# Splitting the normalised keys into high and low parts before the transpose, on the ScalarE and GpSimd queues, with the semaphores and waits around the key and query path redone

A Trainium2 kernel in raw Bass, reviewed for correctness before it was run.

## The reference

~~~python
import math
import jax, jax.numpy as jnp
from jax import lax
import numpy as np
D_MODEL = 1024
BATCH = 1
SEQ = 2048
DEPTH = 1
CHUNK = 64
Q_BLOCK = 128
N_MIXERS = 3
D_FF = 4 * D_MODEL
EPS = 1e-6
A_HEADS = 8
A_HEAD_DIM = D_MODEL // (2 * A_HEADS)
A_V_DIM = 2 * A_HEAD_DIM
POOL_WINDOWS = (2, 4, 8, 16)
POOL_GROUP = D_MODEL // len(POOL_WINDOWS)
C_HEADS = 8
C_HEAD_DIM = D_MODEL // C_HEADS
C_KV_HEADS = 2
IDX_HEADS = 8
IDX_DIM = 64
TOPK_MAX = 256
C_SPLIT_SIZES = (C_HEADS * C_HEAD_DIM, C_KV_HEADS * C_HEAD_DIM, C_KV_HEADS * C_HEAD_DIM,
                 IDX_HEADS * IDX_DIM, IDX_DIM, IDX_HEADS)
C_IN = sum(C_SPLIT_SIZES)
kernel_name = "hybrid_diffattn_pool_dsa_trunk"
def _n_layers_of(mixer):
    return len([i for i in range(DEPTH) if i % N_MIXERS == mixer])
def rms_norm(x, g):
    xf = x.astype(jnp.float32)
    y = xf * lax.rsqrt(jnp.mean(xf * xf, axis=-1, keepdims=True) + EPS)
    return (y * g.astype(jnp.float32)).astype(x.dtype)
def diff_attention(h, w_in, q_g, k_g, lq1, lk1, lq2, lk2, sub_g, w_out, lambda_init):
    B, S, _ = h.shape
    H, Dh = A_HEADS, A_HEAD_DIM
    q, k, v = jnp.split(h @ w_in, 3, axis=-1)
    q = rms_norm(q.reshape(B, S, H, 2, Dh), q_g)
    k = rms_norm(k.reshape(B, S, H, 2, Dh), k_g)
    v = v.reshape(B, S, H, A_V_DIM)
    f32 = jnp.float32
    lam = (jnp.exp(jnp.sum(lq1.astype(f32) * lk1.astype(f32)))
           - jnp.exp(jnp.sum(lq2.astype(f32) * lk2.astype(f32))) + lambda_init)
    nb = S // Q_BLOCK
    qb = q.reshape(B, nb, Q_BLOCK, H, 2, Dh).transpose(1, 0, 2, 3, 4, 5)
    key_chunk = jnp.arange(S) // CHUNK
    scale = Dh ** -0.5
    def block(args):
        qi, bi = args
        q_chunk = (bi * Q_BLOCK + jnp.arange(Q_BLOCK)) // CHUNK
        mask = key_chunk[None, :] <= q_chunk[:, None]
        s = jnp.einsum('bqhmd,bshmd->bhmqs', qi, k).astype(f32) * scale
        s = jnp.where(mask, s, -jnp.inf)
        p = jax.nn.softmax(s, axis=-1)
        pd = (p[:, :, 0] - lam * p[:, :, 1]).astype(v.dtype)
        return jnp.einsum('bhqs,bshe->bqhe', pd, v)
    o = lax.map(block, (qb, jnp.arange(nb)))
    o = o.transpose(1, 0, 2, 3, 4).reshape(B, S, H, A_V_DIM)
    o = rms_norm(o, sub_g) * (1.0 - lambda_init)
    return o.reshape(B, S, H * A_V_DIM) @ w_out
def pool_mixer(h, w_group, scale):
    B, S, D = h.shape
    hf = h.astype(jnp.float32)
    cs = jnp.pad(jnp.cumsum(hf, axis=1), ((0, 0), (1, 0), (0, 0)))
    t = jnp.arange(S)
    outs = []
    for g, w in enumerate(POOL_WINDOWS):
        c = cs[:, :, g * POOL_GROUP:(g + 1) * POOL_GROUP]
        prev = jnp.pad(c, ((0, 0), (w - 1, 0), (0, 0)))[:, :S]
        count = jnp.minimum(t + 1, w).astype(jnp.float32)
        mean = (c[:, 1:] - prev) / count[None, :, None]
        outs.append(mean - hf[:, :, g * POOL_GROUP:(g + 1) * POOL_GROUP])
    pooled = jnp.stack(outs, axis=2).astype(h.dtype)
    y = jnp.einsum('bsgc,gce->bsge', pooled, w_group).reshape(B, S, D)
    return y * scale
def dsa_attention(h, w_in, q_g, k_g, w_out):
    B, S, _ = h.shape
    H, G, Dh = C_HEADS, C_KV_HEADS, C_HEAD_DIM
    R = H // G
    f32 = jnp.float32
    offsets = list(np.cumsum(C_SPLIT_SIZES)[:-1])
    q, k, v, iq, ik, iw = jnp.split(h @ w_in, offsets, axis=-1)
    q = rms_norm(q.reshape(B, S, G, R, Dh), q_g)
    k = rms_norm(k.reshape(B, S, G, Dh), k_g)
    v = v.reshape(B, S, G, Dh)
    iq = iq.reshape(B, S, IDX_HEADS, IDX_DIM)
    iw = iw * (IDX_HEADS ** -0.5)
    topk = min(TOPK_MAX, S // 4)
    nb = S // Q_BLOCK
    qb = q.reshape(B, nb, Q_BLOCK, G, R, Dh).transpose(1, 0, 2, 3, 4, 5)
    iqb = iq.reshape(B, nb, Q_BLOCK, IDX_HEADS, IDX_DIM).transpose(1, 0, 2, 3, 4)
    iwb = iw.reshape(B, nb, Q_BLOCK, IDX_HEADS).transpose(1, 0, 2, 3)
    key_chunk = jnp.arange(S) // CHUNK
    def block(args):
        qi, iqi, iwi, bi = args
        q_chunk = (bi * Q_BLOCK + jnp.arange(Q_BLOCK)) // CHUNK
        admissible = key_chunk[None, :] <= q_chunk[:, None]
        logits = jnp.einsum('bqhd,bsd->bqhs', iqi, ik).astype(f32) * (IDX_DIM ** -0.5)
        score = jnp.einsum('bqh,bqhs->bqs', iwi.astype(f32), jax.nn.relu(logits))
        score = jnp.where(admissible[None], score, -jnp.inf)
        _, idx = lax.top_k(score, topk)
        valid = (idx // CHUNK) <= q_chunk[None, :, None]
        k_sel = jax.vmap(lambda kk, ii: kk[ii])(k, idx)
        v_sel = jax.vmap(lambda vv, ii: vv[ii])(v, idx)
        s = jnp.einsum('bqgrd,bqjgd->bqgrj', qi, k_sel).astype(f32) * (Dh ** -0.5)
        s = jnp.where(valid[:, :, None, None, :], s, -jnp.inf)
        p = jax.nn.softmax(s, axis=-1).astype(v.dtype)
        return jnp.einsum('bqgrj,bqjgd->bqgrd', p, v_sel)
    o = lax.map(block, (qb, iqb, iwb, jnp.arange(nb)))
    o = o.transpose(1, 0, 2, 3, 4, 5).reshape(B, S, H * Dh)
    return o @ w_out
def setup_inputs(seed: int = 0) -> dict:
    key = jax.random.key(seed)
    ks = jax.random.split(key, 24)
    f32 = jnp.float32
    nA, nB, nC = _n_layers_of(0), _n_layers_of(1), _n_layers_of(2)
    def w(k, shape, fan_in, gain=1.0):
        return jax.random.normal(k, shape, f32) * (gain * fan_in ** -0.5)
    def g(k, shape):
        return 1.0 + 0.02 * jax.random.normal(k, shape, f32)
    def lam(k, shape):
        return 0.1 * jax.random.normal(k, shape, f32)
    return {
        "x": jax.random.normal(ks[0], (BATCH, SEQ, D_MODEL), f32),
        "norm1_g": g(ks[1], (DEPTH, D_MODEL)),
        "norm2_g": g(ks[2], (DEPTH, D_MODEL)),
        "a_w_in": w(ks[3], (nA, D_MODEL, 3 * D_MODEL), D_MODEL),
        "a_q_norm_g": g(ks[4], (nA, A_HEAD_DIM)),
        "a_k_norm_g": g(ks[5], (nA, A_HEAD_DIM)),
        "a_lambda_q1": lam(ks[6], (nA, A_HEAD_DIM)),
        "a_lambda_k1": lam(ks[7], (nA, A_HEAD_DIM)),
        "a_lambda_q2": lam(ks[8], (nA, A_HEAD_DIM)),
        "a_lambda_k2": lam(ks[9], (nA, A_HEAD_DIM)),
        "a_subln_g": g(ks[10], (nA, A_V_DIM)),
        "a_w_out": w(ks[11], (nA, A_HEADS * A_V_DIM, D_MODEL), A_HEADS * A_V_DIM, 0.5),
        "b_w_group": w(ks[12], (nB, len(POOL_WINDOWS), POOL_GROUP, POOL_GROUP), POOL_GROUP),
        "b_scale": g(ks[13], (nB, D_MODEL)),
        "c_w_in": w(ks[14], (nC, D_MODEL, C_IN), D_MODEL),
        "c_q_norm_g": g(ks[15], (nC, C_HEAD_DIM)),
        "c_k_norm_g": g(ks[16], (nC, C_HEAD_DIM)),
        "c_w_out": w(ks[17], (nC, C_HEADS * C_HEAD_DIM, D_MODEL), C_HEADS * C_HEAD_DIM, 0.5),
        "mlp_w1": w(ks[18], (DEPTH, D_MODEL, D_FF), D_MODEL),
        "mlp_w2": w(ks[19], (DEPTH, D_FF, D_MODEL), D_FF, 0.5),
    }
def reference(x, norm1_g, norm2_g, a_w_in, a_q_norm_g, a_k_norm_g, a_lambda_q1, a_lambda_k1,
              a_lambda_q2, a_lambda_k2, a_subln_g, a_w_out, b_w_group, b_scale, c_w_in,
              c_q_norm_g, c_k_norm_g, c_w_out, mlp_w1, mlp_w2):
    h = x
    for i in range(DEPTH):
        m, j = i % N_MIXERS, i // N_MIXERS
        u = rms_norm(h, norm1_g[i])
        if m == 0:
            lambda_init = 0.8 - 0.6 * math.exp(-0.3 * i)
            y = diff_attention(u, a_w_in[j], a_q_norm_g[j], a_k_norm_g[j], a_lambda_q1[j],
                               a_lambda_k1[j], a_lambda_q2[j], a_lambda_k2[j], a_subln_g[j],
                               a_w_out[j], lambda_init)
        elif m == 1:
            y = pool_mixer(u, b_w_group[j], b_scale[j])
        else:
            y = dsa_attention(u, c_w_in[j], c_q_norm_g[j], c_k_norm_g[j], c_w_out[j])
        h = h + y
        u = rms_norm(h, norm2_g[i])
        h = h + jnp.square(jax.nn.relu(u @ mlp_w1[i])) @ mlp_w2[i]
    return h
_drawn_inputs = setup_inputs
def setup_inputs(seed=0):
    import zlib
    import numpy as np
    out = dict(_drawn_inputs(seed))
    spreads = {}
    factors = {'norm1_g': 3.651,
     'norm2_g': 4.854,
     'a_q_norm_g': 7.743,
     'a_k_norm_g': 6.673,
     'a_lambda_q1': 5.427,
     'a_lambda_k2': 8.0,
     'a_subln_g': 6.43}
    for name, (base, spread) in spreads.items():
        noise = np.random.default_rng([zlib.crc32(name.encode()), seed]).standard_normal(out[name].shape)
        drawn = base * np.exp(spread * noise) if base else spread * noise
        out[name] = __import__('jax').numpy.asarray(drawn.astype(out[name].dtype))
    for name, factor in factors.items():
        out[name] = (out[name] * factor).astype(out[name].dtype)
    return out
~~~

## The kernel before

This version passed the check below.

Parts that the change does not touch are left out, as marked.

~~~python
from contextlib import ExitStack
from dataclasses import dataclass
import concourse.bass as bass
from concourse import mybir
F32 = mybir.dt.float32
F32R = mybir.dt.float32r
BF16 = mybir.dt.bfloat16
ACT = mybir.ActivationFunctionType
ALU = mybir.AluOpType
AX = mybir.AxisListType
P = 128
S, D, DFF = 2048, 1024, 4096
H, DH = 8, 64
HD = 2 * DH
NT = S // P
KT = D // P
HALF = KT // 2
BANK = 512
TPB = BANK // P
EPS = 1e-6
SCALE = DH ** -0.5
LAMBDA_INIT = 0.2
MASKED = -1e30
US = 4
BIG = 8
# ... lines 26 to 49 left out
GROUPS = sum(banks_of(t) for t in range(NT))
PIECES = sum(count_of(t) for t in range(NT))
WIDE = sum(count_of(t) for t in range(NT) if count_of(t) > 1)
# ... lines 53 to 79 left out
LAST_USERS = last_users()
def output_tile(h, j):
    return j - OUT0 if h == H - 1 else -2
def turn_order():
    order = [("qk", n) for n in range(NT - 1)]
    for a in range(H * NT):
# ... lines 86 to 91 left out
        if j >= BIG:
            order += qk + u + p + o
        else:
            order += p[:1] + p[1:2] + u + p[2:] + qk + o
    order += [("u", NT - OUT0 - 1, n) for n in range(2)]
    order += [("p", H * NT - 1, n) for n in range(banks_of(NT - 1))]
# ... lines 98 to 102 left out
TURNS = {what: i for i, what in enumerate(turn_order())}
TURN_LIST = list(TURNS)
CT = 8
CHUNKS = NT // CT
FT = 4
MADE = ("a11", "a12", "s3", "a22", "s2", "s4", "s1")
FACTORS = ("a11", "a12", "s2", "s1", "s3", "s4", "a22")
NP = len(FACTORS)
# ... lines 111 to 133 left out
STAGE, STAGED = stage_places()
def staged_through(t, place):
    return sum(STAGE[i // 2, o][0] == place for i in range(t + 1) for o in made_with(i))
def attention_engines(nc, ctx, x, norm1_g, w_in, q_g, k_g, lambdas, w_out, sub_g, norm2_g, o_dram, u_dram,
                      h_dram, u_ops, at, banks, mlp):
    def sb(name, shape, dt=F32):
        return ctx.enter_context(nc.sbuf_tensor(name, shape, dt))
    def sem(name):
        return ctx.enter_context(nc.semaphore(name))
    u_ring = at("u_ring", [P, US, 2, KT, P], F32R, 0)
    q_hi = at("q_hi", [P, 2, S], F32R, 64)
    q_lo = at("q_lo", [P, 2, S], F32R, 80)
    k_s = [at("k_s0", [P, 2, S], F32R, 32), at("k_s1", [P, 2, S], F32R, 96)]
    v_s = [at("v_s0", [P, NT, 2 * HD], F32R, 48), at("v_s1", [P, NT, 2 * HD], F32R, 112)]
    p_all = at("p_all", [P, 3, S], F32, 128)
    p1 = p_all[:, 2, :]
    pt_hi = at("pt_hi", [P, 2, BANK], F32R, 152)
    pt_lo = at("pt_lo", [P, 2, BANK], F32R, 156)
    w_raw = at("w_raw", [P, 4, 2, 3, HD], F32, 160)
    w_hi = at("w_hi", [P, KT, 3 * HD], F32R, 172)
    w_lo = at("w_lo", [P, KT, 3 * HD], F32R, 184)
    w_out_hi = at("w_out_hi", [P, KT, D], F32R, 0)
    w_out_lo = at("w_out_lo", [P, KT, D], F32R, 32)
    w_out_raw = at("w_out_raw", [P, KT, D], F32, 32)
    g2_row = at("g2_row", [P, D], F32, 160)
    o_in = at("o_in", [P, D], F32, 164)
    u2_nat = at("u2_nat", [P, D], F32, 168)
    xh = at("xh", [P, 2, D], F32, 172)
    ot_hi = at("ot_hi", [P, 2, D], F32R, 180)
    ot_lo = at("ot_lo", [P, 2, D], F32R, 188)
    rows = mlp.rows
    qkv = rows[:, 0:6 * HD].rearrange("p (a c) -> p a c", a=2)
    qk_sq = rows[:, 6 * HD:6 * HD + 4 * (DH + 1)].rearrange("p (g d) -> p g d", g=4)
    qk_var = sb("qk_var", [P, 4])
    qk_rs = sb("qk_rs", [P, 4])
    qk_nat = sb("qk_nat", [P, 4, 2, DH])
    ident = sb("ident", [P, P])
    mask_l = sb("mask_l", [P, P], BF16)
    mask_r = sb("mask_r", [P, DH], BF16)
    g_q_raw = sb("g_q_raw", [P, 1])
    g_q = sb("g_q", [P, 1])
    g_k_raw = sb("g_k_raw", [P, 1])
    lam_v = sb("lam_v", [P, 4, DH])
    lam_w = qkv[:, 0, 0:2 * DH].rearrange("p (a d) -> p a d", a=2)
    lam_s = sb("lam_s", [P, 2])
    lam_e = sb("lam_e", [P, 2])
    lam_d = sb("lam_d", [P, 1])
    neg_lam = sb("neg_lam", [P, 1])
    minus_half = sb("minus_half", [P, 4])
# ... lines 183 to 188 left out
    neg_c = sb("neg_c", [P, 2])
    o_tmp = sb("o_tmp", [P, 2, HD])
    o_sum = sb("o_sum", [P, 2, HD])
    o_ss = sb("o_ss", [P, 2])
    o_var = sb("o_var", [P, 2])
# ... lines 194 to 201 left out
    h_rs = sb("h_rs", [P, 2])
    full = rows[:, 0:D].rearrange("p (n c) -> p n c", n=2)
    sum_row = qk_nat.rearrange("p g a d -> p (g a d)")
    p_stage = at("p_stage", [P, 3, S], F32R, 128)
    y_stage = at("y_stage", [P, 5, D], F32R, 0)
    def stage(pair, o):
        place = STAGE[pair, o][0]
        if place < 8:
            cols = slice(place // 2 * BANK, (place // 2 + 1) * BANK)
            return (q_hi, q_lo)[place % 2][:, :, cols]
        if place < 11:
# ... lines 213 to 229 left out
    x_loaded = [sem("x_loaded0"), sem("x_loaded1")]
    x_squared, x_var_set, x_rs_set = sem("x_squared"), sem("x_var_set"), sem("x_rs_set")
    u_normed, u_turned = sem("u_normed"), sem("u_turned")
    u_hi_set, u_lo_set = sem("u_hi_set"), sem("u_lo_set")
    u_stored = [sem(f"u_stored{n}") for n in range(US)]
    u_loaded = [sem(f"u_loaded{n}") for n in range(US)]
    w_loaded = [sem(f"w_loaded{n}") for n in range(4)]
    w_hi_set, w_lo_set = sem("w_hi_set"), [sem(f"w_lo_set{n}") for n in range(4)]
    proj_half, qkv_kept = sem("proj_half"), sem("qkv_kept")
    qk_squared, qk_var_set, qk_rs_set = sem("qk_squared"), sem("qk_var_set"), sem("qk_rs_set")
    v_hi_set, v_lo_set, qk_normed, qk_turned = (
        sem("v_hi_set"), sem("v_lo_set"), sem("qk_normed"), sem("qk_turned"))
    q_hi_set, k_hi_set, q_lo_set, k_lo_set = (
        sem("q_hi_set"), sem("k_hi_set"), sem("q_lo_set"), sem("k_lo_set"))
    scored, piece_max, bias_set, exp_done = (
        sem("scored"), sem("piece_max"), sem("bias_set"), sem("exp_done"))
    mask_set = sem("mask_set")
    z_summed, z_inverted, c_set = sem("z_summed"), sem("z_inverted"), sem("c_set")
    combined = sem("combined")
    p_turned, pt_hi_set, pt_lo_set, pv_done = (
        sem("p_turned"), sem("pt_hi_set"), sem("pt_lo_set"), sem("pv_done"))
    o_low_set, o_summed, o_squared, o_var_set, o_rs_set, o_normed = (
        sem("o_low_set"), sem("o_summed"), sem("o_squared"), sem("o_var_set"),
        sem("o_rs_set"), sem("o_normed"))
    o_stored = [sem("o_stored0"), sem("o_stored1")]
    w_out_loaded = [sem("w_out_loaded0"), sem("w_out_loaded1")]
# ... lines 256 to 268 left out
    ALL = H * NT
    def load_weights(engine, hp, pieces):
        for n in pieces:
            if hp:
                engine.wait_ge(w_lo_set[n], hp)
            for s in range(3):
                engine.dma_start(w_raw[:, n, :, s, :],
                             w_view[:, 2 * n:2 * n + 2, s, hp * HD:(hp + 1) * HD])\
                  .then_inc(w_loaded[n], 16)
    def raw_piece(n):
        return w_raw[:, n].rearrange("p a s c -> p (a s c)")
    def w_piece(w, n):
        return w[:, 2 * n:2 * n + 2, :].rearrange("p a c -> p (a c)")
    def act_split_weights(act, hp, pieces):
        for n in pieces:
            if hp:
                act.wait_ge(proj_half, 2 * hp * NT - (1 if n < 2 else 0))
            act.wait_ge(w_loaded[n], (hp + 1) * 48)
            act.activation(w_piece(w_hi, n), raw_piece(n), ACT.Copy).then_inc(w_hi_set, 1)
    def low_weights(engine, hp, n):
        engine.wait_ge(w_hi_set, hp * 4 + n + 1)
        engine.tensor_tensor(w_piece(w_lo, n), raw_piece(n), w_piece(w_hi, n).bitcast(F32), ALU.subtract)\
            .then_inc(w_lo_set[n], 1)
    def pe_project(pe, n, half, quarters=(0, 1)):
        hp, j = split(n)
        if quarters[0] == 0:
            if half == 0 and n:
                pe.wait_ge(qkv_kept, n)
            if j == 0:
                for piece in (2 * half, 2 * half + 1):
                    pe.wait_ge(w_lo_set[piece], hp + 1)
            if hp == 0:
                pe.wait_ge(u_lo_set, n + 1)
            else:
                pe.wait_ge(u_loaded[n % US], 16 * ((n - NT) // US + 1))
        u = u_ring[:, n % US]
        for q in quarters:
            for kt in range(half * HALF + q * 2, half * HALF + q * 2 + 2):
                for part, w in ((0, w_hi), (0, w_lo), (1, w_hi)):
                    last = pe.matmul(proj[:, 0:3 * HD], u[:, part, kt, :], w[:, kt, :],
                                     start=(kt == 0 and part == 0 and w is w_hi),
                                     stop=(kt == KT - 1 and part == 1))
        if quarters[-1] == 1:
            last.then_inc(proj_half, 1)
    def act_keep_qkv(act, n):
        act.wait_ge(proj_half, 2 * n + 2)
        if n >= 2:
            act.wait_ge(qk_normed, n - 1)
            act.wait_ge(v_lo_set, n - 1)
        act.activation(qkv[:, n % 2, :], proj[:, 0:3 * HD], ACT.Copy).then_inc(qkv_kept, 1)
    def act_square_qk(act, n):
        act.wait_ge(qkv_kept, n + 1)
        if n:
            act.wait_ge(qk_var_set, n)
        act.activation(qk_sq[:, :, 0:DH], qkv[:, n % 2, 0:2 * HD].rearrange("p (g d) -> p g d", g=4),
                       ACT.Square, scale=DH ** -0.5).then_inc(qk_squared, 1)
    def dve_sum_qk(dve, n):
        dve.wait_ge(qk_squared, n + 1)
        if n:
            dve.wait_ge(qk_rs_set, n)
        dve.tensor_reduce(qk_var[:, :], qk_sq[:, :, :], AX.X, ALU.add).then_inc(qk_var_set, 1)
    def pool_factor_qk(pool, n):
        pool.wait_ge(qk_var_set, n + 1)
        if n:
            pool.wait_ge(qk_normed, n)
        pool.tensor_tensor(qk_rs[:, :], qk_var[:, :], minus_half[:, :], ALU.pow).then_inc(qk_rs_set, 1)
    def pool_norm_qk(pool, n):
        pool.wait_ge(qk_rs_set, n + 1)
        if n:
            pool.wait_ge(qk_turned, n)
        pool.tensor_tensor(
            qk_nat[:, :, :, :],
            qkv[:, n % 2, 0:2 * HD].rearrange("p (g d) -> p g d", g=4).unsqueeze(2)
            .to_broadcast([P, 4, 2, DH]),
            qk_rs[:, :].unsqueeze(2).unsqueeze(3).to_broadcast([P, 4, 2, DH]),
            ALU.mult).then_inc(qk_normed, 1)
    def act_v(act, n):
        hp, j = split(n)
        act.wait_ge(qkv_kept, n + 1)
        if hp >= 2:
            act.wait_ge(pv_done, (hp - 1) * GROUPS)
        act.activation(v_s[hp % 2][:, j, 0:HD], qkv[:, n % 2, 2 * HD:3 * HD], ACT.Copy).then_inc(v_hi_set, 1)
    def low_v(engine, n):
        hp, j = split(n)
        v = v_s[hp % 2]
        engine.wait_ge(v_hi_set, n + 1)
        engine.tensor_tensor(v[:, j, HD:2 * HD], qkv[:, n % 2, 2 * HD:3 * HD],
                             v[:, j, 0:HD].bitcast(F32), ALU.subtract).then_inc(v_lo_set, 1)
    def slot_of(*what):
        return TURNS[what] % 2
    def wait_slot(pe, *what):
        at = TURNS[what]
        if at < 2:
            return
        last = TURN_LIST[at - 2]
        if last[0] == "p":
            pe.wait_ge(pt_lo_set, group_count(last[1], last[2]))
        elif last[0] == "o":
            pe.wait_ge(ot_lo_set, 2 * last[1] + last[2] + 1)
        elif last[0] == "u":
            wait_rows_used(pe, last[1], last[2])
        else:
            pe.wait_ge(k_lo_set, last[1] + 1)
    def wait_rows_used(pe, t, n):
        pair = t // 2
        if t % 2 == 0:
            pe.wait_ge(u2_lo_set, NP * pair + n + 1)
            pe.wait_ge(u2_kept, 3 * pair + n + 1)
        elif n == 0:
            pe.wait_ge(u2_kept, 3 * pair + 3)
        else:
            pe.wait_ge(u2_sum_set, 4 * pair + 3)
    def pe_turn_qk(pe, n):
        slot = slot_of("qk", n)
        pe.wait_ge(qk_normed, n + 1)
        wait_slot(pe, "qk", n)
        for g in range(4):
            last = pe.transpose(turn[:, slot, g * P:(g + 1) * P],
                                qk_nat[:, g, :, :].rearrange("p a d -> p (a d)"), ident[:, :])
        last.then_inc(qk_turned, 1)
    def turned(slot, g, rows=slice(0, P)):
        return turn[rows, slot, g * 2 * P:(g + 1) * 2 * P].rearrange("p (m r) -> p m r", m=2)
    def act_turned_qk(act, n):
        hp, j = split(n)
        slot, rows = slot_of("qk", n), slice(j * P, (j + 1) * P)
        act.wait_ge(qk_turned, n + 1)
        if hp:
            act.wait_ge(scored, scores_through(n - NT))
        act.activation(q_hi[:, :, rows], turned(slot, 0), ACT.Copy, scale=g_q[:, :]).then_inc(q_hi_set, 1)
        act.activation(k_s[hp % 2][:, :, rows], turned(slot, 1), ACT.Copy).then_inc(k_hi_set, 1)
    def dve_turned_qk(dve, n):
        hp, j = split(n)
        slot, rows, low = slot_of("qk", n), slice(j * P, (j + 1) * P), slice(DH, P)
        k = k_s[hp % 2]
        dve.wait_ge(k_hi_set, n + 1)
        dve.scalar_tensor_tensor(q_lo[:, :, rows], turned(slot, 0), g_q[:, :],
                                 q_hi[:, :, rows].bitcast(F32), ALU.mult, ALU.subtract)\
           .then_inc(q_lo_set, 1)
        dve.tensor_tensor(k[low, :, rows], turned(slot, 1, low), k[low, :, rows].bitcast(F32), ALU.subtract)\
           .then_inc(k_lo_set, 1)
    def pe_scores(pe, a, m):
        h, t = split(a)
        if m == 0:
            if a == 0:
                pe.wait_ge(u_lo_set, NT)
            pe.wait_ge(k_lo_set, a + 1)
            pe.wait_ge(q_lo_set, a + 1)
        rows = slice(t * P, (t + 1) * P)
        for k, (first, banks, place) in enumerate(pieces_of(t, m)):
            if LAST_USERS[a, m, k]:
                pe.wait_ge(exp_done, max(piece_count(*user) for user in LAST_USERS[a, m, k]))
            for bank in range(first, first + banks):
                at, width = place + bank - first, bank_width(t, bank)
                keys = slice(bank * BANK, bank * BANK + width)
                masked = bank == banks_of(t) - 1 and not own_mask(t)
                if masked:
                    pe.matmul(scores[:, at, width - DH:width], mask_l[:, :], mask_r[:, :],
                              start=True, stop=False, skip_group_check=True)
                pe.matmul(scores[:, at, 0:width], q_hi[:, m, rows], k_s[h % 2][:, m, keys],
                          start=not masked, stop=False, skip_group_check=True)
                last = pe.matmul(scores[:, at, 0:width], q_lo[:, m, rows], k_s[h % 2][:, m, keys],
                                 start=False, stop=True, skip_group_check=True)
            last.then_inc(scored, 1)
    def dve_max(dve, a, m, k):
# ... lines 433 to 437 left out
        if own_mask(t):
            dve.memset(scores[0:DH, place + banks - 1, bank_width(t, banks - 1) - DH:bank_width(t, banks - 1)],
                       MASKED).then_inc(mask_set, 1)
            dve.wait_ge(mask_set, masks_through(a, m))
# ... lines 442 to 469 left out
    def dve_combine(dve, a):
# ... lines 471 to 483 left out
        dve.tensor_scalar(neg_c[:, par:par + 1], zs[:, 0:1], rz[:, par, 1:2], neg_lam[:, :],
                          ALU.mult, ALU.mult).then_inc(c_set, 1)
        dve.wait_ge(c_set, a + 1)
        cols = slice(0, (t + 1) * P)
        dve.scalar_tensor_tensor(p_all[:, par, cols], p1[:, cols], neg_c[:, par:par + 1],
                                 p_all[:, par, cols], ALU.mult, ALU.add).then_inc(combined, 1)
    def pe_turn_p(pe, a, n):
        if n == 0:
# ... lines 492 to 505 left out
    def dve_turned_p(dve, a, n):
        g, width = group_count(a, n), bank_width(a % NT, n)
        dve.wait_ge(pt_hi_set, g)
        dve.tensor_tensor(pt_lo[:, g % 2, 0:width], turn[:, slot_of("p", a, n), 0:width],
                          pt_hi[:, g % 2, 0:width].bitcast(F32), ALU.subtract).then_inc(pt_lo_set, 1)
    def pe_values(pe, a, n):
        h, t = split(a)
# ... lines 513 to 531 left out
    def dve_output(dve, a):
# ... lines 533 to 536 left out
        dve.scalar_tensor_tensor(o_sum[:, par, :], o_acc[:, 0:HD], rz[:, par, 0:1], o_tmp[:, par, :],
                                 ALU.mult, ALU.add).then_inc(o_summed, 1)
    def act_square_output(act, a):
        par = a % 2
# ... lines 541 to 567 left out
    def high_w_out(act, kt):
        if kt == 0:
            act.wait_ge(proj_half, 2 * ALL)
        act.wait_ge(w_out_loaded[kt // HALF], 16 * HALF)
        act.activation(w_out_hi[:, kt, :], w_out_raw[:, kt, :], ACT.Copy).then_inc(w_out_hi_set, 1)
    def low_w_out(engine, kt):
        engine.wait_ge(w_out_hi_set, kt + 1)
        engine.tensor_tensor(w_out_lo[:, kt, :], w_out_raw[:, kt, :], w_out_hi[:, kt, :].bitcast(F32),
                             ALU.subtract).then_inc(w_out_lo_set, 1)
    def o_row(t):
        return p_all[:, 0, 0:D] if t == NT - 1 else o_in
    def load_o(sp, t):
        if t == 0:
            for n in range(4):
                sp.wait_ge(w_lo_set[n], H)
            sp.wait_ge(proj_half, 2 * ALL)
            sp.dma_start(g2_row[:, :], norm2_g.to_broadcast([P, D])).then_inc(g2_loaded, 16)
        elif t < NT - 1:
            sp.wait_ge(o_turned, 2 * t)
# ... lines 587 to 638 left out
    def pe_product(pe, t, d, parts=(0, 1)):
        if parts[0] == 0:
# ... lines 641 to 649 left out
            else:
                pe.wait_ge(h_set, 2 * (t - 2) + d + 1)
        cols = slice(d * BANK, (d + 1) * BANK)
        for part in parts:
            for kt in range(part * HALF, part * HALF + HALF):
# ... lines 655 to 682 left out
    def dve_norm_u2(dve, t):
# ... lines 684 to 686 left out
        dve.scalar_tensor_tensor(u2_nat[:, :], xh[:, t % 2, :], h_rs[:, t % 2:t % 2 + 1], g2_row[:, :],
                                 ALU.mult, ALU.mult).then_inc(u2_normed, 1)
    def u2_bank(t, n):
        return scores[:, n, :] if t == NT - 1 else turn[:, slot_of("u", t, n), :]
    def pe_turn_u2(pe, t):
        pe.wait_ge(u2_normed, t + 1)
# ... lines 693 to 704 left out
    def act_factor(act, t, o):
# ... lines 706 to 718 left out
            act.wait_ge(u2_stored[place], 16 * uses)
        elif place < 8:
            act.wait_ge(scored, scores_through(ALL - NT + TPB * (place // 2 + 1) - 1))
        elif place < 11:
            act.wait_ge(p_turned, groups_through(ALL - NT - 1))
            act.wait_ge(combined, ALL - NT)
        else:
            act.wait_ge(multiplied, 2 * NT)
        act.activation(staged(pair, o, 0), by_k(row), ACT.Copy).then_inc(u2_hi_set, 1)
    def act_keep_u2(act, t, n):
        pair = t // 2
        if t == 0 and n == 0:
            act.wait_ge(qk_normed, ALL)
            act.wait_ge(v_lo_set, ALL)
            act.wait_ge(qk_var_set, ALL)
        elif n == 0:
            act.wait_ge(u2_lo_set, NP * pair)
        act.wait_ge(u2_turned, 2 * t + n + 1)
        act.activation(full[:, n, :], u2_bank(t, n), ACT.Copy).then_inc(u2_kept, 1)
    def act_turned_u2(act, t):
        if t % 2 == 0:
            for n in range(2):
                act_keep_u2(act, t, n)
                act_factor(act, t, n)
        else:
            act_factor(act, t, 2)
            act_factor(act, t, 3)
            act.wait_ge(u2_lo_set, NP * (t // 2) + 3)
            act.activation(sum_row, u2_bank(t, 0), ACT.Copy).then_inc(u2_kept, 1)
    def act_sums_u2(act, t):
        if t % 2:
            for o in range(4, NP):
                act_factor(act, t, o)
    def low_factor(dve, t, o):
# ... lines 753 to 756 left out
        dve.wait_ge(u2_hi_set, NP * pair + o + 1)
        dve.tensor_tensor(staged(pair, o, 1), by_k(row), staged(pair, o, 0).bitcast(F32), ALU.subtract)\
           .then_inc(u2_lo_set, 1)
    def dve_turned_u2(dve, t):
# ... lines 761 to 768 left out
        if pair == 0:
            dve.wait_ge(qk_turned, ALL)
        dve.tensor_tensor(sum_row, full[:, 0, :], u2_bank(t, 0), ALU.subtract).then_inc(u2_sum_set, 1)
        dve.wait_ge(u2_turned, 2 * t + 2)
        dve.wait_ge(u2_sum_set, 4 * pair + 1)
        dve.tensor_tensor(full[:, 0, :], u2_bank(t, 1), sum_row, ALU.subtract).then_inc(u2_sum_set, 1)
        low_factor(dve, t, 2)
        low_factor(dve, t, 3)
        dve.wait_ge(u2_kept, 3 * pair + 3)
        dve.tensor_tensor(sum_row, u2_bank(t, 1), sum_row, ALU.add).then_inc(u2_sum_set, 1)
        dve.wait_ge(u2_sum_set, 4 * pair + 2)
        dve.tensor_tensor(full[:, 1, :], full[:, 1, :], full[:, 0, :], ALU.subtract).then_inc(u2_sum_set, 1)
    def dve_sums_u2(dve, t):
        if t % 2:
            for o in range(4, NP):
                low_factor(dve, t, o)
    def load_lambdas(sp):
        with nc.allow_non_contiguous_dma("lambdas, once"):
            for n, v in enumerate(lambdas):
                sp.dma_start(lam_v[:, n, :], v.to_broadcast([P, DH])).then_inc(consts_loaded, 16)
    def load_gains(sp):
        with nc.allow_non_contiguous_dma("gains, once"):
            for half in range(2):
                sp.dma_start(g_q_raw[half * DH:(half + 1) * DH, :], q_g.rearrange("a d -> d a"))\
                  .then_inc(consts_loaded, 16)
                sp.dma_start(g_k_raw[half * DH:(half + 1) * DH, :], k_g.rearrange("a d -> d a"))\
                  .then_inc(consts_loaded, 16)
            sp.dma_start(g_o_raw[:, :], sub_g.rearrange("a d -> d a")).then_inc(consts_loaded, 16)
    def sync(sp):
        for j in range(2):
            sp.dma_start(x_in[:, j, :], x[j * P:(j + 1) * P, :]).then_inc(x_loaded[j], 16)
        sp.dma_start(g1_row, norm1_g.to_broadcast([P, D])).then_inc(g1_loaded, 16)
        load_weights(sp, 0, (0, 1))
        load_lambdas(sp)
# ... lines 803 to 874 left out
    def gpsimd(pool):
# ... lines 876 to 886 left out
            if j >= 2:
                pool.wait_ge(u_normed, j - 1)
            pool.tensor_tensor(x_rs[:, j % 2:j % 2 + 1], x_var[:, j % 2:j % 2 + 1],
                               minus_half[:, 0:1], ALU.pow).then_inc(x_rs_set, 1)
        pool.wait_ge(ident_set, 4)
        x_factor(0)
        x_factor(1)
        low_weights(pool, 0, 0)
        x_factor(2)
        for j in range(NT):
            if j == NT - 1:
                low_weights(pool, 1, 0)
            pool_factor_qk(pool, j)
            if j + 3 < NT:
                x_factor(j + 3)
            pool_norm_qk(pool, j)
            low_v(pool, j)
        def small_step(a, n):
            h, j = split(a)
            if j == 0 and a:
                pool_output(pool, a - 2)
                pool_output(pool, a - 1)
            if n < ALL:
                pool_factor_qk(pool, n)
                pool_norm_qk(pool, n)
                low_v(pool, n)
            if j:
                pool_output(pool, a - 1)
            if h == H - 1 and j <= 3:
                low_w_out(pool, 2 * j)
                low_w_out(pool, 2 * j + 1)
            if output_tile(h, j) >= 0:
                pool_factor_h(pool, output_tile(h, j))
        def big_step(a, n):
            h, j = split(a)
            if j > BIG:
                pool_output(pool, a - 2)
            if j == NT - 1 and h + 2 < H:
                low_weights(pool, h + 2, 0)
                low_weights(pool, h + 2, 1)
            if n < ALL:
                pool_factor_qk(pool, n)
                pool_norm_qk(pool, n)
                low_v(pool, n)
            if j == NT - 1 and h + 2 < H:
                low_weights(pool, h + 2, 2)
                low_weights(pool, h + 2, 3)
            if output_tile(h, j) >= 0:
# ... lines 935 to 944 left out
    def scalar(act):
# ... lines 946 to 953 left out
        def high_u(j):
# ... lines 955 to 958 left out
            act.activation(u_ring[:, j % US, 0].rearrange("p k r -> p (k r)"),
                           flat[:, (j % 2) * D:(j % 2 + 1) * D], ACT.Copy).then_inc(u_hi_set, 1)
        load_weights(act, 0, (2, 3))
        x_square(0)
        x_square(1)
        act_split_weights(act, 0, (0, 1))
        high_u(0)
        act_split_weights(act, 0, (2, 3))
        act.wait_ge(eps_set, 1)
        for j in range(NT):
            if j + 2 < NT:
                x_square(j + 2)
            if j + 1 < NT:
                high_u(j + 1)
            if j == 0:
                act.wait_ge(lam_step, 1)
                act.activation(lam_e[:, :], lam_s[:, :], ACT.Exp).then_inc(lam_step, 1)
                act.activation(g_o[:, :], g_o_raw[:, :], ACT.Copy, scale=1.0 - LAMBDA_INIT)
            if j == NT - 1:
                act_split_weights(act, 1, (0, 1))
            act_keep_qkv(act, j)
            act_square_qk(act, j)
            act_v(act, j)
            if j:
                act_turned_qk(act, j - 1)
        act_split_weights(act, 1, (2, 3))
        def first_step(a, n, nb):
            act_output_low(act, a - 2)
            act_exp(act, a, 0, 0)
            act_turned_p(act, a - 1, 0)
            act_exp(act, a, 1, 0)
            act_square_output(act, a - 2)
            for g in range(1, nb):
                act_turned_p(act, a - 1, g)
            act_norm_output(act, a - 2)
            act_output_low(act, a - 1)
            act_square_output(act, a - 1)
            if n < ALL:
                act_keep_qkv(act, n)
                act_square_qk(act, n)
                act_v(act, n)
            if n - 1 < ALL:
                act_turned_qk(act, n - 1)
            if n >= ALL:
                high_w_out(act, 0)
                high_w_out(act, 1)
        def small_step(a, n, nb):
            h, j = split(a)
            t = output_tile(h, j)
            act_exp(act, a, 0, 0)
            if a:
                act_turned_p(act, a - 1, 0)
            act_exp(act, a, 1, 0)
            for g in range(1, nb):
                act_turned_p(act, a - 1, g)
            if t >= 1:
                act_turned_u2(act, t - 1)
            if a >= 2:
                act_norm_output(act, a - 2)
            if t >= 1:
                act_sums_u2(act, t - 1)
            if n < ALL:
# ... lines 1021 to 1029 left out
                high_w_out(act, 2 * j)
                high_w_out(act, 2 * j + 1)
            if t >= -1:
                act_turned_o(act, t + 1)
            if t >= 0:
                act_square_h(act, t)
        def big_step(a, n, nb):
            h, j = split(a)
            t = output_tile(h, j)
            np = count_of(j)
            if j > BIG:
                act_output_low(act, a - 2)
            for k in range(np):
                act_exp(act, a, 0, k)
            if n - 1 < ALL:
                act_turned_qk(act, n - 1)
            if j > BIG:
                act_square_output(act, a - 2)
            if t >= 1:
                act_turned_u2(act, t - 1)
            if j == NT - 1 and h + 2 < H:
                act_split_weights(act, h + 2, (0, 1))
            act_turned_p(act, a - 1, 0)
            if nb > 1:
                act_turned_p(act, a - 1, 1)
# ... lines 1055 to 1103 left out
    def vector(dve):
        def u_norm(j):
# ... lines 1106 to 1108 left out
            dve.scalar_tensor_tensor(u_nat[:, j % 2, :], x_in[:, j % 2, :], x_rs[:, j % 2:j % 2 + 1],
                                     g1_row, ALU.mult, ALU.mult).then_inc(u_normed, 1)
        def low_u(j):
            dve.wait_ge(u_hi_set, j + 1)
            dve.tensor_tensor(u_ring[:, j % US, 1].rearrange("p k r -> p (k r)"),
                              flat[:, (j % 2) * D:(j % 2 + 1) * D],
                              u_ring[:, j % US, 0].rearrange("p k r -> p (k r)").bitcast(F32),
                              ALU.subtract).then_inc(u_lo_set, 1)
        def lambdas_and_gains():
            dve.wait_ge(consts_loaded, 16 * 9)
            dve.tensor_tensor(lam_w[:, :, :], lam_v[:, 0::2, :], lam_v[:, 1::2, :], ALU.mult)\
               .then_inc(consts_set, 1)
            dve.tensor_scalar(g_q[:, :], g_q_raw[:, :], g_k_raw[:, :], SCALE, ALU.mult, ALU.mult).then_inc(consts_set, 1)
            dve.wait_ge(consts_set, 6)
            dve.tensor_reduce(lam_s[:, :], lam_w[:, :, :], AX.X, ALU.add).then_inc(lam_step, 1)
            dve.wait_ge(lam_step, 2)
            dve.tensor_tensor(lam_d[:, :], lam_e[:, 1:2], lam_e[:, 0:1], ALU.subtract).then_inc(lam_step, 1)
            dve.wait_ge(lam_step, 3)
            dve.tensor_scalar(neg_lam[:, :], lam_d[:, :], LAMBDA_INIT, None, ALU.subtract)\
               .then_inc(lam_step, 1)
        dve.memset(qk_sq[:, :, DH:DH + 1], EPS).then_inc(eps_set, 1)
        dve.wait_ge(g1_loaded, 16)
        u_norm(0)
# ... lines 1132 to 1138 left out
        dve.wait_ge(consts_set, 2)
        dve.memset(mask_l[0:1, 0:DH], 1.0).then_inc(consts_set, 1)
        dve.memset(mask_r[0:1, :], MASKED).then_inc(consts_set, 1)
        for j in range(NT):
# ... lines 1143 to 1393 left out
Y_WEIGHTS = NP
WEIGHTS = 2 * NP
SLOTS = 5
NB = DFF // (FT * P)
ITS = CHUNKS * NB
STARTS = (True, True, False, True, False, False, False)
UP_BANKS = (6, 4, 6, 4, 6, 4, 6)
DOWN_BANKS = (0, 4, 0, 4, 0, 4, 0)
QUARTER_OF_Y = ((0, 0), (0, 0), (0, 1), (1, 1), (1, 1), (0, 1), (1, 0))
ADDED_BEFORE = tuple(max((i for i in range(p) if QUARTER_OF_Y[i] == QUARTER_OF_Y[p]), default=None)
                     for p in range(NP))
LAST_ADDED = {quarter: p for p, quarter in enumerate(QUARTER_OF_Y)}
# ... lines 1406 to 1409 left out
ADDS = 2 * NP
# ... lines 1411 to 1430 left out
class Mlp:
    def __init__(self, nc, ctx, at, u_ops, w1):
        def sem(name):
            return ctx.enter_context(nc.semaphore(name))
        self.rows = ctx.enter_context(nc.sbuf_tensor("rows", [P, 6 * HD + 4 * (DH + 1)], F32))
# ... lines 1436 to 1456 left out
    def high_first_w1(self, act):
        for n in range(2):
            act.wait_ge(self.w1_loaded[n][0], 16)
            act.activation(self.w[n][:, 0, :], self.w1_raw[:, n, 0, :], ACT.Copy).then_inc(self.mlp_w_hi_set, 1)
    def low_first_w1(self, engine, n):
        engine.wait_ge(self.mlp_w_hi_set, n + 1)
        engine.tensor_tensor(self.w[n][:, 1, :], self.w1_raw[:, n, 0, :], self.w[n][:, 0, :].bitcast(F32),
                             ALU.subtract).then_inc(self.w1_lo_set, 1)
def mlp_engines(nc, ctx, h_dram, w1, w2, out, at, banks, mlp, last_tile):
    def sem(name):
        return ctx.enter_context(nc.semaphore(name))
# ... lines 1468 to 1479 left out
    FULL_A = (a11, a12, s2[:, :, :], a21, a11, a12, a22)
# ... lines 1481 to 1521 left out
    def weight_sum(engine, it, layer, name):
# ... lines 1523 to 1544 left out
        else:
            engine.wait_ge(t_set[layer], sum_count(it, layer, "t2"))
            engine.wait_ge(lo_set, it * NP + 2)
            place, ins = b21, (b21, b11)
        engine.tensor_tensor(place, ins[0], ins[1], ALU.subtract).then_inc(t_set[layer], 1)
    def sync(sp):
        def at(value):
            return value if isinstance(value, int) else sp.snap(value)
        def quarter(rows, c, q, tiles):
            th, dh = q
            return rows_of[rows][c, th][:, tiles, dh * BANK:(dh + 1) * BANK]
# ... lines 1556 to 1646 left out
    def scalar(act):
        def high_w(it, w):
# ... lines 1649 to 1664 left out
            else:
                act.wait_ge(t_set[layer], sum_count(it, layer, {2: "t2", 3: "t1", 4: "t3", 6: "t4"}[p]))
            act.activation(weight(w, 0), full_weight(it, w), ACT.Copy).then_inc(w_hi_set, 1)
        def high_a(it, p):
            if p >= 2:
# ... lines 1670 to 1676 left out
            else:
                act.wait_ge(hid_set, it * 4 + C22)
            act.activation(a_hi[:, p % 2], FULL_A[p], ACT.Copy).then_inc(a_hi_set, 1)
        def keep(it, p, place, func=ACT.Copy):
            wait_product(act, it, p)
            wait(act, a_lo_set, it * NP)
# ... lines 1683 to 1737 left out
    def vector(dve):
# ... lines 1739 to 1761 left out
        def body(b, it, chunk, first):
# ... lines 1763 to 1787 left out
            dve.wait_ge(a_lo_set, it * NP + 1)
            dve.tensor_tensor(a11, a11, a21, ALU.subtract).then_inc(s_set, 1)
            dve.wait_ge(s_set, it * 4 + S3)
            dve.tensor_tensor(s2[:, :, :], a22, a11, ALU.subtract).then_inc(s_set, 1)
            low_a(it, 2)
            if first:
                for q in LAST_ADDED:
                    dve.wait_ge(y_loaded[q], 16 * (chunk + 1))
            for p in range(NP):
# ... lines 1797 to 1802 left out
                if p == 0:
                    dve.tensor_tensor(a21, a21, a22, ALU.add).then_inc(s_set, 1)
                    dve.wait_ge(s_set, it * 4 + S2)
                    dve.wait_ge(a_lo_set, it * NP + 2)
                    dve.tensor_tensor(a12, a12, s2[:, :, :], ALU.subtract).then_inc(s_set, 1)
                if p >= 4 and not static(it, ITS - 1):
                    low_w1(it + 1, p - 4)
# ... lines 1810 to 1870 left out
def build_program(nc, x, norm1_g, norm2_g, a_w_in, a_q_norm_g, a_k_norm_g, a_lambda_q1, a_lambda_k1,
                  a_lambda_q2, a_lambda_k2, a_subln_g, a_w_out, mlp_w1, mlp_w2, out):
    scratch = nc.dram_tensor("rows_scratch", [2, S, D], F32).ap()
    h_dram, o_dram = scratch[0], scratch[1]
    u_dram = nc.dram_tensor("u_scratch", [NT, P, 2 * D], F32).ap()
    u_ops = nc.dram_tensor("u_factors", [CHUNKS, NP, 2, P, TPB, 4 * P], F32).ap()
    PLACE = 196
    base = -(-nc.sbuf_base // 32) * 32
    with ExitStack() as ctx:
        ctx.enter_context(nc.sbuf_tensor("place", [P, PLACE * 256], F32))
        def at(name, shape, dt, kb):
            return nc.alloc_sbuf_tensor_at(name, shape, dt, offset=base + kb * 1024)
        banks = ctx.enter_context(nc.psum_tensor("banks", [P, 8, BANK], F32))
# ... lines 1884 to 1910 left out
_INS = ["x", "norm1_g", "norm2_g", "a_w_in", "a_q_norm_g", "a_k_norm_g", "a_lambda_q1", "a_lambda_k1",
        "a_lambda_q2", "a_lambda_k2", "a_subln_g", "a_w_out", "mlp_w1", "mlp_w2"]
def kernel(**inputs):
# ... lines 1914 to 1918 left out
    for name in _INS:
        a = _np.ascontiguousarray(inputs[name])
        arrays[f"in_{name}"] = a
        args.append(nc.dram_tensor(f"in_{name}", a.shape, mybir.dt.from_np(a.dtype), kind="ExternalInput").ap())
    out = nc.dram_tensor("out", (1, S, D), F32, kind="ExternalOutput").ap()
# ... lines 1924 to 1927 left out
~~~

## The change

The keys' float32r high part and remainder are now made in row layout. GpSimd normalises the keys into `k_row`, ScalarE rounds them into the first copy of `qk_nat`, and GpSimd writes the remainder into the second. One transpose then yields the stacked high and low keys, so a single ScalarE copy fills `k_s` and VectorE loses one PSUM subtraction per tile. VectorE is left with only the low part of the queries after the transpose.

~~~diff
--- before.py
+++ after.py
@@ -166,8 +166,9 @@
     qk_sq = rows[:, 6 * HD:6 * HD + 4 * (DH + 1)].rearrange("p (g d) -> p g d", g=4)
     qk_var = sb("qk_var", [P, 4])
     qk_rs = sb("qk_rs", [P, 4])
     qk_nat = sb("qk_nat", [P, 4, 2, DH])
+    k_row = sb("k_row", [P, 2, DH])
     ident = sb("ident", [P, P])
     mask_l = sb("mask_l", [P, P], BF16)
     mask_r = sb("mask_r", [P, DH], BF16)
     g_q_raw = sb("g_q_raw", [P, 1])
@@ -238,10 +239,10 @@
     proj_half, qkv_kept = sem("proj_half"), sem("qkv_kept")
     qk_squared, qk_var_set, qk_rs_set = sem("qk_squared"), sem("qk_var_set"), sem("qk_rs_set")
     v_hi_set, v_lo_set, qk_normed, qk_turned = (
         sem("v_hi_set"), sem("v_lo_set"), sem("qk_normed"), sem("qk_turned"))
-    q_hi_set, k_hi_set, q_lo_set, k_lo_set = (
-        sem("q_hi_set"), sem("k_hi_set"), sem("q_lo_set"), sem("k_lo_set"))
+    k_normed, k_row_hi_set, k_row_lo_set = sem("k_normed"), sem("k_row_hi_set"), sem("k_row_lo_set")
+    q_hi_set, k_set, q_lo_set = sem("q_hi_set"), sem("k_set"), sem("q_lo_set")
     scored, piece_max, bias_set, exp_done = (
         sem("scored"), sem("piece_max"), sem("bias_set"), sem("exp_done"))
     mask_set = sem("mask_set")
     z_summed, z_inverted, c_set = sem("z_summed"), sem("z_inverted"), sem("c_set")
@@ -312,9 +313,9 @@
             last.then_inc(proj_half, 1)
     def act_keep_qkv(act, n):
         act.wait_ge(proj_half, 2 * n + 2)
         if n >= 2:
-            act.wait_ge(qk_normed, n - 1)
+            act.wait_ge(k_normed, n - 1)
             act.wait_ge(v_lo_set, n - 1)
         act.activation(qkv[:, n % 2, :], proj[:, 0:3 * HD], ACT.Copy).then_inc(qkv_kept, 1)
     def act_square_qk(act, n):
         act.wait_ge(qkv_kept, n + 1)
@@ -329,20 +330,34 @@
         dve.tensor_reduce(qk_var[:, :], qk_sq[:, :, :], AX.X, ALU.add).then_inc(qk_var_set, 1)
     def pool_factor_qk(pool, n):
         pool.wait_ge(qk_var_set, n + 1)
         if n:
-            pool.wait_ge(qk_normed, n)
+            pool.wait_ge(k_normed, n)
         pool.tensor_tensor(qk_rs[:, :], qk_var[:, :], minus_half[:, :], ALU.pow).then_inc(qk_rs_set, 1)
     def pool_norm_qk(pool, n):
         pool.wait_ge(qk_rs_set, n + 1)
         if n:
             pool.wait_ge(qk_turned, n)
         pool.tensor_tensor(
-            qk_nat[:, :, :, :],
-            qkv[:, n % 2, 0:2 * HD].rearrange("p (g d) -> p g d", g=4).unsqueeze(2)
-            .to_broadcast([P, 4, 2, DH]),
-            qk_rs[:, :].unsqueeze(2).unsqueeze(3).to_broadcast([P, 4, 2, DH]),
+            qk_nat[:, 0:2, :, :],
+            qkv[:, n % 2, 0:HD].rearrange("p (g d) -> p g d", g=2).unsqueeze(2)
+            .to_broadcast([P, 2, 2, DH]),
+            qk_rs[:, 0:2].unsqueeze(2).unsqueeze(3).to_broadcast([P, 2, 2, DH]),
             ALU.mult).then_inc(qk_normed, 1)
+        if n:
+            pool.wait_ge(k_row_lo_set, n)
+        pool.tensor_tensor(
+            k_row[:, :, :], qkv[:, n % 2, HD:2 * HD].rearrange("p (g d) -> p g d", g=2),
+            qk_rs[:, 2:4].unsqueeze(2).to_broadcast([P, 2, DH]), ALU.mult).then_inc(k_normed, 1)
+    def act_high_k(act, n):
+        act.wait_ge(k_normed, n + 1)
+        if n:
+            act.wait_ge(qk_turned, n)
+        act.activation(qk_nat[:, 2:4, 0, :].bitcast(F32R), k_row[:, :, :], ACT.Copy).then_inc(k_row_hi_set, 1)
+    def pool_low_k(pool, n):
+        pool.wait_ge(k_row_hi_set, n + 1)
+        pool.tensor_tensor(qk_nat[:, 2:4, 1, :], k_row[:, :, :], qk_nat[:, 2:4, 0, :], ALU.subtract)\
+            .then_inc(k_row_lo_set, 1)
     def act_v(act, n):
         hp, j = split(n)
         act.wait_ge(qkv_kept, n + 1)
         if hp >= 2:
@@ -367,9 +382,10 @@
             pe.wait_ge(ot_lo_set, 2 * last[1] + last[2] + 1)
         elif last[0] == "u":
             wait_rows_used(pe, last[1], last[2])
         else:
-            pe.wait_ge(k_lo_set, last[1] + 1)
+            pe.wait_ge(q_lo_set, last[1] + 1)
+            pe.wait_ge(k_set, last[1] + 1)
     def wait_rows_used(pe, t, n):
         pair = t // 2
         if t % 2 == 0:
             pe.wait_ge(u2_lo_set, NP * pair + n + 1)
@@ -380,8 +396,9 @@
             pe.wait_ge(u2_sum_set, 4 * pair + 3)
     def pe_turn_qk(pe, n):
         slot = slot_of("qk", n)
         pe.wait_ge(qk_normed, n + 1)
+        pe.wait_ge(k_row_lo_set, n + 1)
         wait_slot(pe, "qk", n)
         for g in range(4):
             last = pe.transpose(turn[:, slot, g * P:(g + 1) * P],
                                 qk_nat[:, g, :, :].rearrange("p a d -> p (a d)"), ident[:, :])
@@ -394,25 +411,22 @@
         act.wait_ge(qk_turned, n + 1)
         if hp:
             act.wait_ge(scored, scores_through(n - NT))
         act.activation(q_hi[:, :, rows], turned(slot, 0), ACT.Copy, scale=g_q[:, :]).then_inc(q_hi_set, 1)
-        act.activation(k_s[hp % 2][:, :, rows], turned(slot, 1), ACT.Copy).then_inc(k_hi_set, 1)
+        act.activation(k_s[hp % 2][:, :, rows], turned(slot, 1), ACT.Copy).then_inc(k_set, 1)
     def dve_turned_qk(dve, n):
         hp, j = split(n)
-        slot, rows, low = slot_of("qk", n), slice(j * P, (j + 1) * P), slice(DH, P)
-        k = k_s[hp % 2]
-        dve.wait_ge(k_hi_set, n + 1)
+        slot, rows = slot_of("qk", n), slice(j * P, (j + 1) * P)
+        dve.wait_ge(q_hi_set, n + 1)
         dve.scalar_tensor_tensor(q_lo[:, :, rows], turned(slot, 0), g_q[:, :],
                                  q_hi[:, :, rows].bitcast(F32), ALU.mult, ALU.subtract)\
            .then_inc(q_lo_set, 1)
-        dve.tensor_tensor(k[low, :, rows], turned(slot, 1, low), k[low, :, rows].bitcast(F32), ALU.subtract)\
-           .then_inc(k_lo_set, 1)
     def pe_scores(pe, a, m):
         h, t = split(a)
         if m == 0:
             if a == 0:
                 pe.wait_ge(u_lo_set, NT)
-            pe.wait_ge(k_lo_set, a + 1)
+            pe.wait_ge(k_set, a + 1)
             pe.wait_ge(q_lo_set, a + 1)
         rows = slice(t * P, (t + 1) * P)
         for k, (first, banks, place) in enumerate(pieces_of(t, m)):
             if LAST_USERS[a, m, k]:
@@ -727,9 +741,9 @@
         act.activation(staged(pair, o, 0), by_k(row), ACT.Copy).then_inc(u2_hi_set, 1)
     def act_keep_u2(act, t, n):
         pair = t // 2
         if t == 0 and n == 0:
-            act.wait_ge(qk_normed, ALL)
+            act.wait_ge(k_normed, ALL)
             act.wait_ge(v_lo_set, ALL)
             act.wait_ge(qk_var_set, ALL)
         elif n == 0:
             act.wait_ge(u2_lo_set, NP * pair)
@@ -895,15 +909,19 @@
         x_factor(2)
         for j in range(NT):
             if j == NT - 1:
                 low_weights(pool, 1, 0)
+            if j:
+                pool_low_k(pool, j - 1)
             pool_factor_qk(pool, j)
             if j + 3 < NT:
                 x_factor(j + 3)
             pool_norm_qk(pool, j)
             low_v(pool, j)
         def small_step(a, n):
             h, j = split(a)
+            if n - 1 < ALL:
+                pool_low_k(pool, n - 1)
             if j == 0 and a:
                 pool_output(pool, a - 2)
                 pool_output(pool, a - 1)
             if n < ALL:
@@ -918,8 +936,10 @@
             if output_tile(h, j) >= 0:
                 pool_factor_h(pool, output_tile(h, j))
         def big_step(a, n):
             h, j = split(a)
+            if n - 1 < ALL:
+                pool_low_k(pool, n - 1)
             if j > BIG:
                 pool_output(pool, a - 2)
             if j == NT - 1 and h + 2 < H:
                 low_weights(pool, h + 2, 0)
@@ -969,8 +989,10 @@
             if j + 2 < NT:
                 x_square(j + 2)
             if j + 1 < NT:
                 high_u(j + 1)
+            if j:
+                act_high_k(act, j - 1)
             if j == 0:
                 act.wait_ge(lam_step, 1)
                 act.activation(lam_e[:, :], lam_s[:, :], ACT.Exp).then_inc(lam_step, 1)
                 act.activation(g_o[:, :], g_o_raw[:, :], ACT.Copy, scale=1.0 - LAMBDA_INIT)
@@ -983,8 +1005,10 @@
                 act_turned_qk(act, j - 1)
         act_split_weights(act, 1, (2, 3))
         def first_step(a, n, nb):
             act_output_low(act, a - 2)
+            if n - 1 < ALL:
+                act_high_k(act, n - 1)
             act_exp(act, a, 0, 0)
             act_turned_p(act, a - 1, 0)
             act_exp(act, a, 1, 0)
             act_square_output(act, a - 2)
@@ -1004,8 +1028,10 @@
                 high_w_out(act, 1)
         def small_step(a, n, nb):
             h, j = split(a)
             t = output_tile(h, j)
+            if n - 1 < ALL:
+                act_high_k(act, n - 1)
             act_exp(act, a, 0, 0)
             if a:
                 act_turned_p(act, a - 1, 0)
             act_exp(act, a, 1, 0)
@@ -1038,8 +1064,10 @@
             t = output_tile(h, j)
             np = count_of(j)
             if j > BIG:
                 act_output_low(act, a - 2)
+            if n - 1 < ALL:
+                act_high_k(act, n - 1)
             for k in range(np):
                 act_exp(act, a, 0, k)
             if n - 1 < ALL:
                 act_turned_qk(act, n - 1)
~~~

## The check

The check is the build for the chip, then a run in the instruction-level simulator with its race detector on. The run must end, and the outputs must be finite and agree with the reference within bounds. The ways it can end:

A. it passes
B. a data race: two accesses to the same memory (SBUF, PSUM or DRAM) that nothing orders, a PSUM bank conflict among them
C. a semaphore race: a wait that different increments can meet, or an increment or clear that is not ordered with a wait and can change what the wait sees
D. deadlock or hang: instructions wait on each other for ever, whether the build finds the cycle, the simulator stops, or the run times out
E. NaN or inf turns up in an output or on the way
F. wrong values: finite, but they differ from the reference by more than the check allows
G. a read of memory that was never written or still holds another tile's data, or an access out of bounds
H. the build refuses the kernel: no space, an operand or instruction that the hardware rules do not allow, or a check of the builder such as low-precision accumulation
I. the chip stops the program with an error

## The review, before the run

**Values and layout.** The transpose of `qk_nat[:, g, :, :]` puts copy 0 on partitions 0–63 and copy 1 on 64–127. `k_s` therefore holds high rows over low rows, as before. Rounding the high part to F32R a second time changes nothing, and the remainder is rounded once, as before. Shapes agree: `[P, 2, DH]` on both sides of all three new operations. Every byte of `qk_nat` is written before `pe_turn_qk` reads it. Safe.

**`k_row`.** `pool_norm_qk` writes it after `k_row_lo_set >= n`. That implies `pool_low_k(n-1)` is done and, through `k_row_hi_set`, that `act_high_k(n-1)` is done. GpSimd's own read-after-write goes through `k_normed` and ScalarE. Safe.

**`qk_nat`.** The query half waits for `qk_turned >= n`. The high keys wait for the same count in `act_high_k`. The low keys follow through `k_row_hi_set`. PE waits for both `qk_normed` and `k_row_lo_set`. The later reuse as `sum_row` waits for `qk_turned >= ALL`. Safe.

**`qkv`, `qk_rs`.** Their release moves to `k_normed`, which the second and later GpSimd operation signals. The old code relied on the same in-order completion on VectorE, where `k_lo_set` covered `q_lo`. Safe.

**Counts.** `act_high_k` and `pool_low_k` run for 0..14 in the prologue. They then run at `n - 1` in every kind of main step while `n - 1 < ALL`, giving 128 each. `k_set`, `q_lo_set` and `k_normed` also reach 128. Each new semaphore has one incrementing place.

**Deadlock.** In main steps `pool_low_k(n-1)` comes first on GpSimd. `act_high_k(n-1)` comes before the exponentials, and it needs only the previous step's norm and transpose. In the last prologue trip GpSimd runs `low_weights(pool, 1, 0)` before `pool_low_k(14)`. That needs the first half of `pe_project(15)`, so PE must project tile 15 before `pe_turn_qk(14)`. It must also transpose `u` for tile j+1 before `pe_turn_qk(j-1)`. The PE order is not shown, but ScalarE's order (`act_keep_qkv(j)` … `act_turned_qk(j-1)`) suggests it.

**Space.** `k_row` adds 512 bytes per partition beside the 196 KiB `place`. The visible small tensors come to about 10.5 KiB of the roughly 12 KiB left, so this is tight but plausible.

**The `turn` bank.** This place deserves the least trust. `turn[:, slot, :]` holds four groups of 128 fp32 columns, 512 in all, which is exactly one 2 KiB PSUM bank. ScalarE issues two reads of it back to back in `act_turned_qk`. The first reads `turned(slot, 0)`, columns 0–255, into `q_hi` and increments `q_hi_set`. The second reads `turned(slot, 1)`, columns 256–511, into `k_s` and increments `k_set`.

Before the change `dve_turned_qk` waited for `k_hi_set`, so both ScalarE reads had finished before VectorE touched the bank. Now it has only `dve.wait_ge(q_hi_set, n + 1)`. The moment ScalarE finishes the query copy, VectorE may read `turned(slot, 0)` while ScalarE reads `turned(slot, 1)`.

Both reads cover all 128 partitions of the same bank, and no semaphore orders them either way. `k_set` is awaited only by PE, in `wait_slot` and `pe_scores`. The columns are disjoint and both accesses are reads, but that does not help. The Trainium skill's "PSUM — Partial Sum Buffer" says ScalarE and VectorE accesses to one bank and quadrant collide, reads against reads and disjoint columns included.

The timing makes an overlap likely. The key copy covers 256 elements per partition and starts right behind the query copy, just when VectorE is released. The first occurrence is tile 0 in the prologue.

The rest of the visible code keeps such pairs apart: `dve_turned_p` waits for `pt_hi_set`, and `low_u` waits for `u_hi_set`. The old code never visibly waited on `q_hi_set`, and its `k_hi_set` wait also kept this pair apart.

Chances: A 13%, B 70%, C 1%, D 7%, E 1%, F 2%, G 1%, H 4%, I 1%.

Forecast: B

## The result

The version failed with a data race.

~~~text
PsumBankConflict: PSUM bank conflict (core 0): DVE READ(banks) and the earlier Activation READ(banks) both use PSUM bank 4, partitions 0-31, and nothing orders them: the earlier instruction is Activation instruction #28 and engine DVE is only synchronized with Activation instructions through #27. Two engines may not access one 2048-byte PSUM bank within the same 32-partition quadrant at the same time, reads included and whether or not their bytes overlap (here partitions 0-127 on Activation and 0-127 on DVE): the bank is one single-ported RAM per partition and the hardware does not arbitrate. On trn2 the NEFF runs to completion and NRT reports TRAINIUM_NC_ERROR_TYPE_PSUM_COLLISION (NRT_EXEC_COMPLETED_WITH_ERR, code 1004), a colliding read can return corrupted data and a colliding Activation or DVE write is mostly dropped; measured for every pairing of a PE write, an Activation read or write and a DVE read or write in one block, clean across quadrants and across banks. Order the two with a semaphore wait, or put them on different banks. (neuron-cc's scheduler fences such pairs, in a pass concourse does not run; Tile serializes the accesses to each PSUM bank.)
Prior Instruction I-4073 : ACT Activation out=[dt.float32r@k_s0_65_set:[[4096, 128], [2048, 2], [1, 128]]] in=[dt.float32@banks_set+2304:[[4096, 128], [1, 256]], 0, 1, 0] func=ActivationFunctionType.Copy  update:S[k_set]++1
Current Instruction I-10166 : DVE TensorScalarPtr wait:S[q_hi_set]>=1 out=[dt.float32r@q_lo_64_set:[[4096, 128], [2048, 2], [1, 128]]] in=[dt.float32@banks_set+2048:[[4096, 128], [1, 256]], dt.float32@g_q_set:[[1, 128], [1, 1]], dt.float32@q_hi_63_set:[[4096, 128], [2048, 2], [1, 128]]] op0=AluOpType.mult reverse0=False op1=AluOpType.subtract reverse1=False apply_transpose=False is_tensor_scalar_addr=False is_scalar_tensor_tensor=True is_tensor_tensor_scan=False negate_second_output=False  update:S[q_lo_set]++1
~~~

## The repair

A later version passed the same check. Against the failing version:

~~~diff
--- before.py
+++ after.py
@@ -378,19 +378,18 @@
         last = TURN_LIST[at - 2]
         if last[0] == "p":
             pe.wait_ge(pt_lo_set, group_count(last[1], last[2]))
         elif last[0] == "o":
             pe.wait_ge(ot_lo_set, 2 * last[1] + last[2] + 1)
         elif last[0] == "u":
             wait_rows_used(pe, last[1], last[2])
         else:
             pe.wait_ge(q_lo_set, last[1] + 1)
-            pe.wait_ge(k_set, last[1] + 1)
     def wait_rows_used(pe, t, n):
         pair = t // 2
         if t % 2 == 0:
             pe.wait_ge(u2_lo_set, NP * pair + n + 1)
             pe.wait_ge(u2_kept, 3 * pair + n + 1)
         elif n == 0:
             pe.wait_ge(u2_kept, 3 * pair + 3)
         else:
             pe.wait_ge(u2_sum_set, 4 * pair + 3)
@@ -410,19 +409,19 @@
         slot, rows = slot_of("qk", n), slice(j * P, (j + 1) * P)
         act.wait_ge(qk_turned, n + 1)
         if hp:
             act.wait_ge(scored, scores_through(n - NT))
         act.activation(q_hi[:, :, rows], turned(slot, 0), ACT.Copy, scale=g_q[:, :]).then_inc(q_hi_set, 1)
         act.activation(k_s[hp % 2][:, :, rows], turned(slot, 1), ACT.Copy).then_inc(k_set, 1)
     def dve_turned_qk(dve, n):
         hp, j = split(n)
         slot, rows = slot_of("qk", n), slice(j * P, (j + 1) * P)
-        dve.wait_ge(q_hi_set, n + 1)
+        dve.wait_ge(k_set, n + 1)
         dve.scalar_tensor_tensor(q_lo[:, :, rows], turned(slot, 0), g_q[:, :],
                                  q_hi[:, :, rows].bitcast(F32), ALU.mult, ALU.subtract)\
            .then_inc(q_lo_set, 1)
     def pe_scores(pe, a, m):
         h, t = split(a)
         if m == 0:
             if a == 0:
                 pe.wait_ge(u_lo_set, NT)
             pe.wait_ge(k_set, a + 1)
~~~

## Which parts matter

Each of these was run through the same check:

- only the part of the repair at lines 387 to 387 (from `pe.wait_ge(k_set, last[1] + 1)`) of the failing version: failed with a data race, as before
- only the part of the repair at lines 419 to 419 (from `dve.wait_ge(q_hi_set, n + 1)`) of the failing version: passed the check

## Why

**The bank.** `pe_turn_qk` puts four 128-column fp32 transposes into `turn[:, slot, ...]`. That is 512 columns, one 2048-byte PSUM bank. The first half, `turned(slot, 0)`, is the queries and the second half, `turned(slot, 1)`, is the keys.

The tool's operands agree. The DVE read starts at `banks_set+2048` and the ScalarE read at `banks_set+2304`. 2048 / 512 = 4, and 2304 lies 256 columns into the same bank, so both are in bank 4 on partitions 0-127.

**The order of events.** `act_turned_qk` issues two ScalarE copies.

1. The copy into `q_hi` reads columns 0–255 and ends with `.then_inc(q_hi_set, 1)`.
2. The copy into `k_s` reads columns 256–511 and ends with `.then_inc(k_set, 1)`.

`dve_turned_qk` starts with `dve.wait_ge(q_hi_set, n + 1)` and then reads `turned(slot, 0)`. That wait is met when copy 1 ends. Nothing makes VectorE wait for copy 2, and nothing makes copy 2 wait for VectorE.

So two engines may read one bank at the same time. The message states this: the earlier instruction is Activation #28, the one with `update:S[k_set]++1`, and DVE is synchronized only through #27. #27 is not printed, but the program order and the wait fit the query copy.

The printed wait is `S[q_hi_set]>=1`. With `n + 1` as the awaited value, that is n = 0, the first tile.

**What the change removed.** The earlier version had `dve.wait_ge(k_hi_set, n + 1)`, met by the second ScalarE copy. It served the key subtraction on VectorE as a data dependency. It also kept VectorE off the bank until both ScalarE reads were over. When the subtraction went away, the wait was narrowed to the data that remained, `q_hi`, and the bank ordering went with it.

**The repair.** The line that matters is `dve.wait_ge(k_set, n + 1)` in `dve_turned_qk`. Applied alone, it passed. VectorE now starts only after the second copy. The `q_hi` data is covered too, because the copy that writes it comes first on ScalarE's in-order queue. This is a real ordering between the two accesses, so it cures the fault and does not merely quiet the checker.

**The other line.** Removing `pe.wait_ge(k_set, last[1] + 1)` from `wait_slot` does nothing for the fault. Alone, it left the data race as before. It is a tidy-up that the real repair allows: once VectorE waits for `k_set`, reaching `q_lo_set >= n + 1` already implies that the key copy of that tile is done.

In the failing version the line could not be dropped on that ground. There `q_lo_set` said nothing about the key copy of the same tile, so without the line only other waits could have kept PE from transposing new data into the bank under that copy. Whether they do for every turn is not worked out here, and whether the run with only that line removed would have reported this second pair is not settled by the result shown.

**What stays open.** The message names only one pair. The passing repair shows that the check found no further fault behind it, but not how many tiles raised the same conflict. Splitting queries and keys over two banks, the other way out the tool names, was not run.

## On a chip

Yes, it can do harm if the two reads overlap in time: the page "PSUM — Partial Sum Buffer" reports ScalarE and VectorE reads of one bank and quadrant colliding on trn2 in 20 of 20 executes with overlapping streams, disjoint columns included, with status 1004; colliding readers mostly get wrong data, less of it for smaller footprints. Here the key copy follows directly behind the query copy that releases VectorE, so overlap is plausible, but this kernel itself was not run on a chip.

## The review in hindsight

The review was right on the letter, the pair and the place. The deciding step was to ask what the old wait had covered besides its data: "Before the change `dve_turned_qk` waited for `k_hi_set`, so both ScalarE reads had finished before VectorE touched the bank." It worked out that the four groups fill exactly one bank. It then refused to let disjoint columns or read-against-read count as safe. It also named tile 0 as the first occurrence, which the printed `S[q_hi_set]>=1` confirms.

One supporting remark is weak. The review cites `low_u` as a visible case where the code "keeps such pairs apart", but the place of `flat` is not printed and the body of the matching ScalarE step only in part, so that example cannot be fully checked here. The remark that timing makes an overlap likely was not needed either: the checker objects to missing order, whatever the timing.

## What to carry to other kernels

When an operation is dropped and its engine's wait is narrowed to the remaining data, list everything the old wait ordered, including other engines' reads of the same PSUM bank. On trn2, ScalarE and VectorE need an ordering per bank and 32-partition quadrant, even for two reads of disjoint columns. If one engine makes several accesses to a bank in a row, check that the other engine's wait covers the last of them as well as the one that produced the operand, and that the next access to the bank waits for the other engine in turn.
